# A change to a kernel

A Trainium2 kernel in raw Bass. Each change is traced through the code before it is run; then its result is given, and at the end why.

## The inputs

From the reference program:

~~~python
D_MODEL = 1024
BATCH = 1
SEQ = 256
DEPTH = 2
N_A_LAYERS = (DEPTH + 1) // 2
N_C_LAYERS = DEPTH // 2
D_FF = 4 * D_MODEL
EPS = 1e-6
NEG = -1e30
CONV_WIDTH = D_MODEL // 2
CONV_GROUPS = 8
CONV_K = 3
MLA_HEADS = 8
MLA_NOPE = 64
MLA_ROPE = 32
MLA_V = 64
MLA_KV_RANK = 256
MLA_Q_RANK = 3 * MLA_KV_RANK
ROPE_THETA = 10000.0
MLA_Q_BLOCK = 128
A_IN = 3 * CONV_WIDTH + MLA_Q_RANK + MLA_KV_RANK + MLA_ROPE
A_MIX = CONV_WIDTH + MLA_HEADS * MLA_V
NSA_HEADS = 16
NSA_GROUPS = 4
NSA_REP = NSA_HEADS // NSA_GROUPS
NSA_DH = 64
CMP_LEN = 32
CMP_STRIDE = 16
SLC_LEN = 64
N_SEL = 16
WINDOW = 512
NSA_Q_BLOCK = 32
FORCE_BONUS = 1e4
KV_W = NSA_GROUPS * NSA_DH
C_MIX = NSA_HEADS * NSA_DH
C_IN = C_MIX + 6 * KV_W + 3 * NSA_HEADS
CHUNK = 64
N_META = 16
PAD_FRONT = 128 - N_META
Q_BLOCK = 128
NORM_EPS = 1e-6
NEG_INF = -1e30
A_HEADS = 8
A_DIM = 64
IDX_HEADS = 8
IDX_DIM = 64
IDX_SCALE = (IDX_DIM ** -0.5) * (IDX_HEADS ** -0.5)
TOPK_MAX = 256
B_HEADS = 4
B_DK = 64
B_DV = 128
def setup_inputs(seed=0):
    out = dict(first_inputs(seed))
    for name, value in second_inputs(seed + 1).items():
        if name != "x":
            out[name + "_2"] = value
    return out
def setup_inputs(seed=0):
    import zlib
    import numpy as np
    out = dict(_drawn_inputs(seed))
    spreads = {}
    factors = {'a_q_norm': 6.515,
     'a_kv_norm': 4.178,
     'c_cmp_pe_k': 8.0,
     'rel_bias_2': 8.0,
     'norm_g_2': 3.895,
     'final_g_2': 2.878,
     'gla_gate_b_2': 5.421}
    for name, (base, spread) in spreads.items():
        noise = np.random.default_rng([zlib.crc32(name.encode()), seed]).standard_normal(out[name].shape)
        drawn = base * np.exp(spread * noise) if base else spread * noise
        out[name] = __import__('jax').numpy.asarray(drawn.astype(out[name].dtype))
    for name, factor in factors.items():
        out[name] = (out[name] * factor).astype(out[name].dtype)
    return out
~~~

## The kernel

This version passes the check below. Parts that the changes do not touch are left out, as marked.

~~~python
from collections import namedtuple
from contextlib import ExitStack
import numpy as np
import concourse.bass as bass
from concourse import mybir
F32 = mybir.dt.float32
F32R = mybir.dt.float32r
ALU = mybir.AluOpType
ACT = mybir.ActivationFunctionType
AX = mybir.AxisListType
P = 128
SEQ, D = 256, 1024
KD = D // P
# ... lines 14 to 17 left out
NEG = -1e30
# ... lines 19 to 21 left out
MLA_H, MLA_NOPE, MLA_ROPE, MLA_QD = 8, 64, 32, 96
CONV_W = 512
Q_RANK, KV_RANK = 768, 256
NSA_H, NSA_G, NSA_R, DH = 16, 4, 4, 64
CMP_LEN, CMP_STRIDE = 32, 16
N_CMP = (SEQ - CMP_LEN) // CMP_STRIDE + 1
CMP_PAD = 32
# ... lines 29 to 44 left out
X1 = slice(META, TT)
CHUNK_TILES = 16
RING = 3
HALF = CHUNK_TILES // 2
# ... lines 49 to 52 left out
    def tile(self, name, lead, rows, cols):
        self.tiles.append((name, lead, list(rows), list(cols)))
# ... lines 55 to 57 left out
    def ends(self, *group):
        self.end[group] = len(self.tiles)
# ... lines 60 to 77 left out
def weight_plan():
    plan = Plan()
    def feature_major(group, name, lead, col_sets, rows=None, n_rows=None, together=False, per=1):
        rows = list(range(n_rows)) if rows is None else rows
# ... lines 82 to 87 left out
        for m, cols in enumerate(col_sets):
# ... lines 89 to 102 left out
    def spans(start, n):
        return [range(start + P * i, start + P * i + P) for i in range(n)]
# ... lines 105 to 126 left out
    feature_major(("a_q",), "a_w_q_up", 0, [range(MLA_QD * h, MLA_QD * h + MLA_QD) for h in range(MLA_H)],
                  n_rows=Q_RANK, per=2)
# ... lines 129 to 132 left out
    mlp(0)
    kv = NSA_H * DH
# ... lines 135 to 146 stand in the diff
    feature_major(("b_first",), "w_in_ab_2", 0, [small] + spans(2048, 4), n_rows=D, together=True)
    feature_major(("b_aq",), "w_in_ab_2", 0, spans(0, 4), n_rows=D)
# ... lines 149 to 179 left out
PARAMS = {}
def param_plan():
    at = 0
# ... lines 183 to 193 left out
        at, n = PARAMS[name]
# ... lines 195 to 227 left out
    src = i.copy()
# ... lines 229 to 235 left out
    bias = -slopes[None, :, None] * (t[:, None, None] - centre[None, None, :])
    bias = np.where(end[None, None, :] <= t[:, None, None], bias, NEG)
# ... lines 238 to 288 left out
    at, places = 0, {}
# ... lines 290 to 293 left out
def pack_constants(c, places, total):
    out = np.zeros((P, total), np.float32)
    for name, a in c.items():
        at, n = places[name]
        out[:a.shape[0], at:at + n] = a
    return out
class Evacuations:
    def __init__(self):
        self.bank, self.done, self.before = {}, {}, {}
        self.n = {"dve": 0, "act": 0}
    def stage(self, banks, products):
        last = {}
        for i, (group, by, *place) in enumerate(products):
            b = place[0] if place else banks[i % len(banks)]
            self.n[by] += 1
            self.bank[group], self.done[group] = b, (by + "_evac", self.n[by])
            self.before[group] = last.get(b)
            last[b] = group
        return self
def evacuation_plan():
    def of(name, n, by):
        return [((name, i), by[i % len(by)]) for i in range(n)]
    dve, act = ["dve"], ["act"]
    e = Evacuations()
# ... lines 318 to 325 stand in the diff
            + of("b_iw", 1, dve) + of("b_dist", 2, act) + aq[2:4] + of("g_q", 2, dve) + of("g_k", 2, dve) + of("g_v", 3, act)
            + [kd[0], att[0], kd[1], att[1], ak[0], kd[2], att[2], kd[3], att[3], att[4], ak[1]] + of("g_new", N_CH - 1, dve)
            + ak[2:4] + of("g_out", GLA_H, act) + of("b_av", 3, act) + of("g_norm", GLA_H, dve)
            + [(gate, "dve", (3, 5)[n % 2]) for n, gate in enumerate(gates)])
    def at(name, i, by, b):
# ... lines 331 to 367 left out
        self.plan, self.banks = plan, banks
    def product(self, *group):
        name, value = self.plan.done[group]
        return self.all[name], value
    def emptied(self, *group):
        name, value = self.banks.done[group]
        return self.all[name], value
class Tiles:
    def __init__(self, nc, ctx, n_c1, n_c2, places, places2):
        def sb(name, shape, where=ctx, dtype=F32):
            return where.enter_context(nc.sbuf_tensor(name, shape, dtype))
        self.places, self.places2 = places, places2
        self.psum = ctx.enter_context(nc.psum_tensor("psum", [P, 8 * 512], F32))
# ... lines 381 to 384 left out
        self.ident = sb("identity", [P, P])
# ... lines 386 to 388 left out
        self.h_high = sb("operand_high", [P, KD, TT], dtype=F32R)
        self.h_low = sb("operand_low", [P, KD, TT], dtype=F32R)
        self.sq = sb("squares", [P, KD, TT])
        self.mT = sb("branch_out", [P, KD, TT])
        self.cols = sb("norm_columns", [P, 8])
        def units(name, own):
# ... lines 395 to 402 left out
        with ExitStack() as first:
            self.con = sb("constants", [P, n_c1 - P], first)
            with ExitStack() as own:
# ... lines 406 to 415 left out
                self.a_tmp = sb("a_tmp", [P, MLA_H, SEQ], own)
# ... lines 417 to 423 stand in the diff
                self.c_hv4 = sb("c_hidden_v", [64, NSA_G, NSA_R, CMP_PAD], own)
                self.c_kcz = sb("c_kc", [P, 2, NSA_G, N_CMP], own)
                self.c_vcb = sb("c_vc", [P, NSA_G, NSA_R, DH], own)
                self.c_kz = sb("c_k", [P, 2, 2, NSA_G, SEQ], own)
# ... lines 428 to 438 stand in the diff
            self.b_ikz = sb("b_ik", [P, 2, TT], own)
# ... lines 440 to 477 left out
            self.y_low = sb("y_low", [P, KD, SEQ], own, F32R)
# ... lines 479 to 492 left out
    def bank(self, b, n=1):
        return self.psum[:, 512 * b:512 * (b + n)]
    def const(self, name):
        at, n = self.places[name]
        return self.con[:, at:at + n]
    def const2(self, name):
        at, n = self.places2[name]
        return self.con2[:, at:at + n]
    def param(self, name):
        at, n = PARAMS[name]
        return self.par[:, at:at + n]
class Order:
    def __init__(self, engine, sem):
        self.engine, self.sem, self.n = engine, sem, 0
    def step(self, ins):
        ins.then_inc(self.sem, 1)
        self.n += 1
    def after(self):
        self.engine.wait_ge(self.sem, self.n)
RAWS, PROBS, TURNED = 2, 4, 2
COLS = [(0, P), (P, 3 * P)]
UC = K1 + K2 + META
A_UNITS, C_UNITS = MLA_H, 2 * NSA_H
C_FIRST = A_UNITS
# ... lines 517 to 522 left out
MIX = {name: n for n, name in enumerate(("c", "ab", "cd"))}
POST_BANK = {"a": 2, "mlp0": 1, "c": 2, "mlp1": 1}
POST = {name: n for n, name in enumerate(POST_BANK)}
PARTS = ((0, 1), (2, 3), (4, 5), (6,), (7,))
# ... lines 527 to 532 stand in the diff
    n = m // 2 if m < KD - 2 else m - 3
    return banks[n], slice((m % 2) * SEQ, (m % 2 + 1) * SEQ) if m < KD - 2 else slice(0, SEQ)
# ... lines 535 to 550 left out
        self.nc, self.t, self.s, self.plan, self.n = nc, t, s, plan, 0
# ... lines 552 to 562 left out
    def behind(self, *group):
        self.upto(self.plan.consumed[group] + SPLITS)
    def beyond(self, group, n):
        self.upto(self.plan.consumed_by(self.plan.end[group] + n) + SPLITS)
def scalar_program(nc, t, sig, x_d, params_d, const_d, const2_d):
    act, s = nc.scalar, sig.s
    bank = t.bank
    weights = WeightRounder(nc, t, s, sig.plan)
    own = Order(act, s.act_order)
    evacuated = [0]
    def emptied(ins, *group):
        evacuated[0] += 1
        assert sig.banks.done[group] == ("act_evac", evacuated[0]), group
        ins.then_inc(s.act_evac, 1)
    def bank_of(*group):
        return bank(sig.banks.bank[group])
    def wait_product(*group):
        weights.behind(*group)
        act.wait_ge(*sig.product(*group))
    def pairs(b, n=2):
        return b[:, 0:n * SEQ].rearrange("p (m n) -> p m n", m=n)
    def root(sums, width, y, tmp):
        own.step(act.activation(tmp, sums, ACT.Ln, bias=t.zero_one[:, 1:2], scale=1.0 / width))
        own.after()
        return act.activation(y, tmp, ACT.Exp, scale=-0.5)
# ... lines 588 to 614 left out
    def out_project(norm, n):
        for m in range(KD):
            if m < KD - 1:
                weights.behind("out", n, m)
            if m in PART_OF:
                act.wait_ge(*sig.product("out", n, m))
                post_square(PARTS[PART_OF[m]], bank(OUT_BANKS[PART_OF[m]]))
        post_root(norm)
    def mlp(layer, gain, before, last):
        hidden, relu, high, _ = t.mlp[layer]
        base, norm = 2 * FF_STEPS * layer, "mlp" + str(layer)
        round_first(norm, gain, X1, x_added(before), room_beyond(last, FF_STEP))
        def up(j):
            half = j % 2
            for pair in range(2):
# ... lines 630 to 635 left out
                if j >= 2 and pair == 0:
                    act.wait_ge(*sig.product("down", layer, j - 2, KD - 1))
                act.wait_ge(s.hidden_squared, n)
                act.copy(high[:, half, mine, :], hidden[:, half, mine, :]).then_inc(s.hidden_rounded, 1)
# ... lines 640 to 644 left out
        for m in range(KD):
            if m < KD - 2:
                weights.behind("down", layer, FF_STEPS - 1, m)
            if m in PART_OF:
# ... lines 649 to 657 stand in the diff
                    act.wait_ge(s.unit_turned, first + i - PROBS + 1)
                for n, (c0, c1) in enumerate(COLS):
                    ins = act.activation(prob[:, i % PROBS, c0:c1], raw[:, i % RAWS, c0:c1], ACT.Exp,
                                         bias=stat[:, i % PROBS, n:n + 1], accum_out=stat[:, i % PROBS, 2 + n:3 + n])
                ins.then_inc(s.unit_exped, 1)
            u = i - 3
            if 0 <= u < units:
# ... lines 665 to 670 stand in the diff
    def mixer_a():
        def ready(k):
# ... lines 673 to 681 left out
        def inner_norm(i, src, k0, n_t, width):
            act.activation(t.sq[:, 0:n_t, 0:SEQ], src[:, :, :], ACT.Square).then_inc(s.inner_squared, 1)
# ... lines 684 to 707 left out
        for k in range(4):
            act.copy(t.h_high[:, k, X1], t.a_yc[:, k, :]).then_inc(s.y_rounded, 1)
        def head_out(u):
            if u % 2:
                act.wait_ge(s.unit_weighed, u + 1)
                act.copy(t.h_high[:, 4 + u // 2, X1], bank(4 + u // 2 % 2)[:, 0:SEQ]).then_inc(s.y_rounded, 1)
        causal_units(0, A_UNITS, t.a_units, head_out)
        out_project("a", 0)
    def mixer_c():
        round_first("c", t.param("norm_mix_pre")[:, 8:16], X1, x_added("mlp0"), room_beyond(("down", 0, FF_STEPS - 1, KD - 1), 8))
        weights.behind("c_zk")
        wait_product("c_v")
        wait_columns("c")
# ... lines 721 to 727 stand in the diff
        for which in "kv":
            weights.behind("c_hid", which)
# ... lines 730 to 752 stand in the diff
        for i in (1, 2):
# ... lines 754 to 761 left out
    def head_root(kind, first, h, toks, tmp):
        act.wait_ge(s.norm_summed, first + h + 1)
        sums = bank_of(kind + "_norm", h)[:, 0:toks.stop - toks.start]
        root(sums, DV, t.sq[:, GLA_H + h, toks], t.mT[:, tmp + h, toks]).then_inc(s.norm_root, 1)
# ... lines 766 to 1008 left out
        self.nc, self.t, self.s, self.plan, self.n = nc, t, s, plan, 0
# ... lines 1010 to 1018 left out
    def behind(self, *group):
        self.upto(self.plan.consumed[group] + SPLITS)
    def beyond(self, group, n):
        self.upto(self.plan.consumed_by(self.plan.end[group] + n) + SPLITS)
def vector_program(nc, t, sig):
    dve, s = nc.vector, sig.s
    bank = t.bank
    weights = WeightSplitter(nc, t, s, sig.plan)
    own = Order(dve, s.dve_order)
    evacuated = [0]
    def emptied(ins, *group):
        evacuated[0] += 1
        assert sig.banks.done[group] == ("dve_evac", evacuated[0]), group
        ins.then_inc(s.dve_evac, 1)
    def bank_of(*group):
        return bank(sig.banks.bank[group])
    def wait_product(*group):
        weights.behind(*group)
        dve.wait_ge(*sig.product(*group))
    def pairs(b, n=2):
        return b[:, 0:n * SEQ].rearrange("p (m n) -> p m n", m=n)
# ... lines 1040 to 1052 left out
    def first_lows(norm, gain, toks, add, room=None):
# ... lines 1054 to 1069 left out
        for i, rows in tiles:
# ... lines 1071 to 1085 left out
        rstd = t.sq[:, KD - 2, X1]
# ... lines 1087 to 1091 left out
        rstd = t.mT[rows, 0, X1]
        return dve.tensor_tensor(dst, src, rstd if n is None else rstd[:, None, :].to_broadcast([rows.stop - rows.start, n, SEQ]), ALU.mult)
    def out_project(norm, n, gain):
        for m in range(KD):
            if m < KD - 1:
                weights.behind("out", n, m)
            if m in PART_OF:
                post_part(norm, PART_OF[m], bank(OUT_BANKS[PART_OF[m]]), gain)
        post_newton(norm)
    def mlp(layer, gain_pre, gain, before, last):
        hidden, relu, high, low = t.mlp[layer]
# ... lines 1103 to 1107 left out
        rstd = t.mT[:, 0, X1][:, None, :].to_broadcast([P, 2, SEQ])
        def up(j):
            half = j % 2
            for pair in range(2):
                weights.behind(*(("up", layer, 0) if j == 0 else ("up", layer, j, pair)))
                mine, n = slice(2 * pair, 2 * pair + 2), base + 2 * j + pair + 1
                dve.wait_ge(*sig.product(*(("up", layer, 0) if j == 0 else ("up", layer, j, pair))))
# ... lines 1115 to 1117 left out
                dve.tensor_tensor(low[:, half, mine, :], hidden[:, half, mine, :], high[:, half, mine, :].bitcast(F32),
                                  ALU.subtract).then_inc(s.hidden_split, 1)
# ... lines 1120 to 1124 left out
        for m in range(KD):
            if m < KD - 2:
                weights.behind("down", layer, FF_STEPS - 1, m)
# ... lines 1128 to 1134 stand in the diff
            own.step(dve.reciprocal(stat[:, u % PROBS, 4:6], stat[:, u % PROBS, 2:4]))
        def biased(u):
            scores = bank(u % 2)[:, 0:3 * P]
            dve.wait_ge(s.unit_scored, first + u + 1)
            if u >= RAWS:
                dve.wait_ge(s.unit_exped, first + u - RAWS + 1)
# ... lines 1141 to 1145 left out
        def tops(u):
            dve.wait_ge(s.unit_biased, first + u + 1)
# ... lines 1148 to 1156 left out
        for i in range(units + 4):
# ... lines 1158 to 1164 left out
                own.step(dve.tensor_tensor(place, place, gate(i - 2), ALU.mult))
            if i < units:
# ... lines 1167 to 1172 stand in the diff
        dve.wait_ge(s.y_rounded, n)
        dve.tensor_tensor(t.h_low[:, k, toks], src, t.h_high[:, k, toks].bitcast(F32), ALU.subtract).then_inc(s.y_low, 1)
    def mixer_a():
# ... lines 1176 to 1180 left out
        rstd, both = t.mT[:, 0, X1], t.mT[:, 2, X1]
# ... lines 1182 to 1195 left out
        def inner_norm(i, src, k0, n_t, gain, width):
            rstd = t.mT[:, 3, 0:SEQ]
# ... lines 1198 to 1273 left out
    def mixer_c():
# ... lines 1275 to 1286 left out
        for j, emb in enumerate(("pe_k", "pe_v")):
            for half in range(2):
                src = t.c_zT[:, j, :, 16 * half:16 * half + 16 * N_CMP].rearrange("p g (n l) -> p g n l", l=16)
                place = t.param(emb)[0:64, None, None, 16 * half:16 * half + 16].to_broadcast([64, NSA_G, N_CMP, 16])
                dve.tensor_tensor(t.c_blk[64 * half:64 * half + 64, j], src, place, ALU.add).then_inc(s.c_blocks, 1)
# ... lines 1292 to 1302 left out
        weights.behind("c_v")
# ... lines 1304 to 1321 stand in the diff
        own.step(dve.tensor_scalar(t.c_gel[:], t.c_gel[:], 0.5, None, ALU.mult))
        own.after()
# ... lines 1324 to 1372 stand in the diff
        dve.wait_ge(s.norm_root, first + h + 1)
# ... lines 1374 to 1379 left out
    def add_out(dst, src):
        dve.tensor_tensor(dst, src, dst, ALU.add).then_inc(s.sum_added, 1)
    def mixer_ab():
        dve.wait_ge(s.constants_2_loaded, 16)
        gain, rstd = t.param("norm_g")[:, 0:8], t.mT[:, 0, T2]
# ... lines 1385 to 1396 left out
        def queries(m):
            dve.wait_ge(*sig.product("b_aq", m))
            emptied(dve.tensor_tensor(t.b_aq[:, m, :], bank_of("b_aq", m)[:, 0:TT], rstd, ALU.mult), "b_aq", m)
# ... lines 1400 to 1613 left out
        gain, rstd = t.param("norm_g")[:, 8:16], t.mT[:, 0, X1]
# ... lines 1615 to 1781 left out
        rstd = t.mT[:, 0, X1]
# ... lines 1783 to 1796 left out
        self.nc, self.t, self.s, self.plan = nc, t, s, plan
        self.at, self.have = 0, 0
    def take(self, n=1):
        while self.plan.tiles[self.at] is None:
            self.at += 1
        half, k = divmod(self.at, HALF)
        assert k + n <= HALF
        if half >= self.have:
            self.nc.tensor.wait_ge(self.s.weights_split, half + 1)
            self.have = half + 1
        self.at += n
        cols = slice(k * P, (k + n) * P)
        return self.t.w_high[:, half % SPLITS, cols], self.t.w_low[:, half % SPLITS, cols]
    def finished(self, ins, *group):
        if group:
            assert self.plan.end[group] == self.at, group
        if self.at in self.plan.half_end:
            ins.then_inc(self.s.half_done, 1)
        elif group:
            ins.then_inc(self.s.part_done, 1)
def tensor_program(nc, t, sig):
    pe, s, plan = nc.tensor, sig.s, sig.plan
    bank = t.bank
    w = WeightReader(nc, t, s, plan)
    def matmul(out, lhs, rhs, start, stop):
        return pe.matmul(out, lhs, rhs, start=start, stop=stop, skip_group_check=True)
    def multiply(out, weight, x, start, stop):
        (wh, wl), (xh, xl) = weight, x
        matmul(out, wh, xh, start, False)
        matmul(out, wh, xl, False, False)
        return matmul(out, wl, xh, False, stop)
    def operand(ks, toks):
        return [(t.h_high[:, k, toks], t.h_low[:, k, toks]) for k in ks]
    def wait_free(*group):
        before = sig.banks.before[group]
        if before is not None:
            pe.wait_ge(*sig.emptied(*before))
    def wait_emptied(name, n):
        for i in range(n):
            pe.wait_ge(*sig.emptied(name, i))
# ... lines 1837 to 1839 left out
        for i, first, rows in tiles:
# ... lines 1841 to 1843 left out
        for _ in range(n):
            pe.matmul(bank(b)[:, 0:P], t.ones[:, :], t.ones[:, :], start=True, stop=True)
    def product(out, xs, group=(), before=None):
        for k, x in enumerate(xs):
            if before is not None:
                before(k)
            weight = w.take()
            ins = multiply(out, weight, x, k == 0, k == len(xs) - 1)
            w.finished(ins, *(group if k == len(xs) - 1 else ()))
    def project(name, n_tiles, xs, width, before=None):
        per = 512 // width
        for g in range((n_tiles + per - 1) // per):
            wait_free(name, g)
            b = bank(sig.banks.bank[name, g])
            n = min(per, n_tiles - g * per)
            for m in range(n):
                product(b[:, m * width:(m + 1) * width], xs, (name, g) if m == n - 1 else (), before)
# ... lines 1861 to 1866 left out
    def project_tokens(name, xs, firsts, n_cols, before=None):
        for i in range(len(firsts)):
            wait_free(name, i)
        per = (n_cols + P - 1) // P
# ... lines 1871 to 1881 left out
        ins = matmul(bank(PRE_BANK[norm])[:, 0:toks.stop - toks.start], t.ones[:, :], t.sq[:, k, toks], k == 0, k == KD - 2)
# ... lines 1883 to 1891 left out
    def post_stats(norm, m):
        if m < KD - 2:
            pe.wait_ge(s.post_paired, 3 * POST[norm] + m // 2 + 1)
        else:
            pe.wait_ge(s.post_squared, len(PARTS) * POST[norm] + PART_OF[m] + 1)
        ins = matmul(bank(POST_BANK[norm])[:, 0:SEQ], t.ones[:, :], t.sq[:, m, X1], m == 0, m == KD - 1)
        if m == KD - 1:
            ins.then_inc(s.post_summed, 1)
    def end_branch(norm):
        post_stats(norm, KD - 1)
        keep_clock(0, 8)
    def out_project(norm, n):
        def late(k):
            if k == KD - 2:
                post_stats(norm, KD - 2)
# ... lines 1907 to 1913 left out
    def mlp(layer):
        norm = "mlp" + str(layer)
        _, _, high, low = t.mlp[layer]
# ... lines 1917 to 1949 left out
            down(j)
# ... lines 1951 to 1966 stand in the diff
                ins = pe.transpose(bank(2 + u % 2)[:, blk * P:(blk + 1) * P], prob[:, u % PROBS, blk * P:(blk + 1) * P], t.ident[:, :])
            ins.then_inc(s.unit_turned, 1)
        def weigh(u):
            out, opens, closes = out_of(u)
            v0, v1 = values(u)
            pe.wait_ge(s.unit_copied, first + u + 1)
# ... lines 1973 to 1975 left out
        t_units = t.a_units if first == 0 else t.c_units
# ... lines 1977 to 1982 stand in the diff
                weigh(i - 4)
    def mixer_a():
        hk = operand(range(KD), X1)
# ... lines 1986 to 2024 left out
        def out_of(u):
            if u % 2 == 0 and u >= 4:
                pe.wait_ge(s.y_low, 4 + (u - 4) // 2 + 1)
# ... lines 2028 to 2031 left out
        pe.wait_ge(s.y_low, 8)
        out_project("a", 0)
    def mixer_c():
        hk = operand(range(KD), X1)
# ... lines 2036 to 2038 left out
        pre_stats("c", KD - 2, X1)
# ... lines 2040 to 2046 stand in the diff
            ins = pe.matmul(bank(sig.banks.bank["c_gates_turned", 0])[:, 48 * i:48 * i + 48], t.mT[0:48, 2, META + P * i:META + P * i + P],
                            t.ident[0:48, 0:48], start=True, stop=True)
        ins.then_inc(s.c_gates_turned, 1)
        pe.wait_ge(s.c_blocks, 4)
        for j, which in enumerate("kv"):
            wait_free("c_hid", j)
            parts = w.take(8)
            for l in range(16):
                for part in parts:
                    ins = pe.matmul(bank(sig.banks.bank["c_hid", j])[0:64, 0:NSA_G * N_CMP], part[:, DH * l:DH * l + DH].bitcast(F32),
# ... lines 2057 to 2110 stand in the diff
            wait_free("g_kd", c)
            b = bank(sig.banks.bank["g_kd", c])
# ... lines 2113 to 2154 left out
        hk = operand(range(KD), T2)
# ... lines 2156 to 2160 left out
        def unit(name, m, before=None):
# ... lines 2162 to 2298 left out
        hk, hq = operand(range(KD), T2), operand(range(KD), X1)
# ... lines 2300 to 2407 left out
        ys = [(t.y_high[:, k, :], t.y_low[:, k, :]) for k in range(KD)]
# ... lines 2409 to 2420 left out
        def late(k):
            if k == KD - 2:
                final_stats(KD - 2)
# ... lines 2424 to 2472 left out
        sig = Signals(nc, ctx, plan, evacuation_plan())
# ... lines 2474 to 2489 left out
    plan = weight_plan()
# ... lines 2491 to 2494 left out
        "weights": pack_weights(a, plan.tiles),
# ... lines 2496 to 2507 left out
~~~

## The check

Each version is built for the chip and then run in the instruction-level simulator with its race detector on. The run must end, and the outputs must be finite and agree with the reference within bounds. A version can fail by a data race, a semaphore race, a deadlock, NaN or inf, wrong values, a read of memory that it has not written, or a refusal by the build. The simulator fills memory that was never written with NaN and refuses most reads of bytes that still belong to an earlier tile. The race detector takes semaphore waits and drains, with what follows from them, as order. Queue order serves between TensorE's matmuls and transposes, except in the row-tile case below; on another engine it does not order a compute instruction's write after an earlier compute instruction's read, whatever the distance. It also counts as data races, when nothing orders them, two engines on one PSUM bank and 32-partition quadrant, reads included; two matmuls from different row tiles of one tiling mode into one bank and quadrant; and two Pool instructions in which different Q7 cores both read or both write the same 16 partitions, the cores being counted from each operand's start partition. A wait on an engine's compute instruction covers its earlier compute instructions. Most reads of SBUF or PSUM bytes last written under another tensor's name are refused, padding included.

## Change 1, to the kernel above

~~~diff
--- before.py
+++ after.py
@@ -135,12 +135,28 @@
     feature_major(("c_zk",), "c_w_in", 0, spans(kv, 4) + spans(kv + 512, 2) + spans(kv + 1024, 2), n_rows=D, together=True)
     token_major("c_v", "c_w_in", 0, list(range(kv + 768, kv + 1024)) + list(range(kv + 1280, kv + 1536)), D)
     feature_major(("c_gates",), "c_w_in", 0, [range(kv + 1536, kv + 1536 + 48)], n_rows=D)
-    feature_major(("c_q_first",), "c_w_in", 0, spans(0, 2), n_rows=D, per=2)
+    def c_queries(m):
+        feature_major(("c_q", m), "c_w_in", 0, [spans(0, 8)[m]], n_rows=D, together=True)
+    c_queries(0)
     for which in "kv":
         plan.tiles.extend([("cmp_w1", which, i) for i in range(8)])
         plan.ends("c_hid", which)
-    feature_major(("c_q",), "c_w_in", 0, spans(256, 6), n_rows=D, per=2)
-    feature_major(("out", 1), "c_w_out", 0, spans(0, 8), n_rows=D)
+    for m in range(1, KD):
+        c_queries(m)
+    def c_out(k, m):
+        plan.tile("c_w_out", 0, range(P * k, P * k + P), spans(0, 8)[m])
+        if k == KD - 1:
+            plan.ends("out", 1, m)
+    for k in range(KD - 1):
+        c_out(k, 0)
+        c_out(k, 1)
+    for k in range(KD):
+        c_out(k, 2)
+    c_out(KD - 1, 0)
+    c_out(KD - 1, 1)
+    for m in range(3, KD):
+        for k in range(KD):
+            c_out(k, m)
     mlp(1)
     ba = list(range(4168, 4184))
     small = list(range(2560, 2624)) + ba + ba + list(range(2624, 2632))
@@ -318,8 +334,10 @@
     e.stage(range(6), of("a_cq", 3, dve) + of("a_ckv", 1, dve) + of("a_kr", 1, dve)
             + of("a_gc", 2, dve) + of("a_u", 2, dve) + of("a_gb", 2, dve) + of("a_swap", 1, dve)
             + of("a_q", 4, ["dve", "act"]) + of("a_rope", 4, dve) + of("a_k", 2, dve) + of("a_v", 2, act))
-    e.stage((2, 0, 4, 5, 3, 1), of("c_z", 2, dve) + of("c_k", 2, dve) + of("c_v", 2, act) + of("c_gates", 1, dve)
-            + of("c_q_first", 1, dve) + of("c_hid", 2, dve) + of("c_gates_turned", 1, act) + of("c_q", 3, dve) + of("c_kc", 1, dve) + of("c_vc", 1, dve))
+    e.stage((2, 0, 4, 5, 3, 1), of("c_z", 2, dve) + of("c_k", 2, dve) + of("c_v", 2, act)
+            + [(("c_gates", 0), "dve", 6), (("c_q", 0), "dve", 2), (("c_hid", 0), "dve", 4), (("c_hid", 1), "dve", 5),
+               (("c_gates_turned", 0), "act", 6), (("c_q", 1), "dve", 3), (("c_kc", 0), "dve", 7), (("c_vc", 0), "dve", 7)]
+            + [(("c_q", m), "dve", 6 + m % 2) for m in range(2, KD)])
     aq, ak, kd, att = of("b_aq", 4, dve), of("b_ak", 4, dve), of("g_kd", N_CH - 1, act), of("g_att", N_CH, dve)
     gates = [(name, m) for name in ("b_gb", "b_ga") for m in range(4)]
     e.stage((2, 0, 4, 5, 3, 1, 6), of("b_small", 1, dve) + of("b_iq", 4, dve) + aq[0:2] + of("g_gate", 2, dve)
@@ -417,7 +435,9 @@
                 self.a_units = units("a", own)
             self.mlp[0] = mlp(0)
             with ExitStack() as own:
-                self.c_zT = sb("c_z", [64, 2, NSA_G, SEQ], own)
+                with ExitStack() as blocks:
+                    self.c_zT = sb("c_z", [64, 2, NSA_G, SEQ], blocks)
+                self.c_y_low = sb("c_y_low", [P, KD, SEQ], own, F32R)
                 self.c_blk = sb("c_blocks", [P, 2, NSA_G, N_CMP, 16], own)
                 self.c_hid = sb("c_hidden", [64, 2, NSA_G * N_CMP], own)
                 self.c_gel = sb("c_gelu", [64, 2, NSA_G * N_CMP], own)
@@ -428,11 +448,13 @@
                 self.c_val = sb("c_v", [P, 2, 2 * NSA_G * DH], own)
                 self.c_gates = sb("c_gates", [P, 2, 3 * NSA_H], own)
                 self.c_qT = sb("c_q", [P, KD, SEQ], own)
-                self.c_cs = sb("c_cmp_raw", [P, 2, NSA_H, N_CMP], own)
-                self.c_cst = sb("c_cmp_stat", [P, 2, NSA_H], own)
-                self.c_pc = sb("c_cmp_prob", [P, 2, NSA_H, CMP_PAD], own)
+                self.c_cs = sb("c_cmp_raw", [P, NSA_G, 2, NSA_R, N_CMP], own)
+                self.c_cst = sb("c_cmp_stat", [P, NSA_G, 2, NSA_R], own)
+                self.c_weight = sb("c_cmp_weight", [P, 2, NSA_H], own)
+                self.c_pc = sb("c_cmp_prob", [P, NSA_G, 2, NSA_R, CMP_PAD], own)
                 self.c_pct = sb("c_cmp_turned", [P, NSA_G, 2, P], own)
                 self.c_units = units("c", own)
+                self.c_y_high = sb("c_y_high", [P, KD, SEQ], own, F32R)
         self.con2 = sb("constants_2", [P, n_c2])
         self.mlp[1] = mlp(1)
         with ExitStack() as own:
@@ -527,6 +549,8 @@
 PART_OF = {part[-1]: n for n, part in enumerate(PARTS)}
 OUT_BANKS, DOWN_BANKS, FINAL_BANKS = (6, 7, 4, 5, 3), (4, 5, 6, 7, 3), (0, 1, 2, 3, 4)
 UP_BANKS = 3
+CMP_UNIT, CMP_COLS, CMP_N = 2, 3 * P, 2 * NSA_R * N_CMP
+C_OUT_AT = {25: 0, 26: 1, 27: 2, 28: 3, 29: 4, 30: 5, 33: 6}
 STICK_OUT = ((6, slice(0, SEQ)), (6, slice(SEQ, 2 * SEQ)), (7, slice(0, SEQ)), (4, slice(0, SEQ)))
 GATE_AT = (0, 1, 2, 3, 4, 5, 6, 7)
 def place_of(banks, m):
@@ -649,9 +673,11 @@
                 act.wait_ge(*sig.product("down", layer, FF_STEPS - 1, m))
                 post_square(PARTS[PART_OF[m]], bank(DOWN_BANKS[PART_OF[m]]))
         post_root(norm)
-    def causal_units(first, units, bufs, head_out):
+    def causal_units(first, units, bufs, head_out, between=None, turned_too=None):
         raw, prob, turned, stat = bufs
         for i in range(units + 4):
+            if between is not None:
+                between(i)
             if i < units:
                 act.wait_ge(s.unit_topped, first + i + 1)
                 if i >= PROBS:
@@ -665,6 +691,8 @@
                 act.wait_ge(s.unit_turned, first + u + 1)
                 if u >= TURNED:
                     act.wait_ge(s.unit_weighed, first + u - TURNED + 1)
+                if turned_too is not None:
+                    turned_too(u)
                 act.copy(turned[:, u % TURNED, :], bank(2 + u % 2)[:, 0:3 * P]).then_inc(s.unit_copied, 1)
             if i >= 4:
                 head_out(i - 4)
@@ -721,7 +749,7 @@
         for i in range(2):
             emptied(act.activation(t.c_val[:, i, :], bank_of("c_v", i), ACT.Copy, scale=t.cols[:, i:i + 1]), "c_v", i)
         weights.behind("c_gates", 0)
-        weights.behind("c_q_first", 0)
+        weights.behind("c_q", 0)
         act.wait_ge(s.c_gates_turned, 1)
         emptied(act.activation(t.c_gates[:, :, :], bank_of("c_gates_turned", 0)[:, 0:96].rearrange("p (i n) -> p i n", i=2),
                                ACT.Tanh, scale=0.5), "c_gates_turned", 0)
@@ -730,23 +758,28 @@
         act.wait_ge(s.c_gelu_in, 1)
         act.activation(t.c_gel[:], t.c_gel[:], ACT.Tanh, scale=float(np.sqrt(2.0 / np.pi))).then_inc(s.c_gelu_out, 1)
         act.preload_act_table_set("natural_log_exp_and_others")
-        for g in range(3):
-            weights.behind("c_q", g)
-        by_tile = t.c_cs[:, :, :, :].rearrange("p t h n -> p t (h n)")
-        act.wait_ge(s.c_cmp_topped, 1)
-        act.activation(by_tile, by_tile, ACT.Exp).then_inc(s.c_cmp_exped, 1)
+        weights.behind("c_q", 1)
+        def between(i):
+            g, at = divmod(i, 8)
+            if i % 4 == 0 and 4 <= i <= 24:
+                weights.behind("c_q", i // 4 + 1)
+            if i == 30:
+                weights.beyond(("c_q", KD - 1), HALF)
+            if g < NSA_G and at == CMP_UNIT + 1:
+                act.wait_ge(s.c_cmp_topped, g + 1)
+                by_tile = t.c_cs[:, g].rearrange("p t h n -> p (t h n)")
+                act.activation(by_tile, by_tile, ACT.Exp).then_inc(s.c_cmp_exped, 1)
+        def turned_too(u):
+            g, tile = u // 8, u % 8 - CMP_UNIT
+            if tile in (0, 1):
+                act.copy(t.c_pct[:, g, tile, :], bank(2 + u % 2)[:, CMP_COLS:CMP_COLS + P]).then_inc(s.c_cmp_copied, 1)
         def head_out(u):
-            if u == 0:
-                for tile in range(2):
-                    act.wait_ge(s.c_cmp_turned, tile + 1)
-                    act.copy(t.c_pct[:, :, tile, :], bank(6 + tile).rearrange("p (g q) -> p g q", g=NSA_G)).then_inc(s.c_cmp_copied, 1)
             if u % 4 == 3:
                 act.wait_ge(s.unit_weighed, C_FIRST + u + 1)
-                act.copy(t.h_high[:, u // 4, X1], bank(4 + u // 4 % 2)[:, 0:SEQ]).then_inc(s.y_rounded, 1)
-        causal_units(C_FIRST, C_UNITS, t.c_units, head_out)
-        act.wait_ge(s.y_low, 16)
+                act.copy(t.c_y_high[:, u // 4, :], bank(4 + u // 4 % 2)[:, 0:SEQ]).then_inc(s.y_rounded, 1)
+        causal_units(C_FIRST, C_UNITS, t.c_units, head_out, between, turned_too)
+        out_project("c", 1)
         act.dma_start(t.con2[:, :], const2_d).then_inc(s.constants_2_loaded, 16)
-        out_project("c", 1)
     def tokens_by_chunk(name, dst):
         wait_product(name)
         emptied(act.activation(dst[0:META, 0, :], bank_of(name, 0)[0:META], ACT.Copy, scale=t.cols[0:META, 0:1]), name, 0)
@@ -1128,7 +1161,7 @@
             if m in PART_OF:
                 post_part(norm, PART_OF[m], bank(DOWN_BANKS[PART_OF[m]]), gain)
         post_newton(norm)
-    def causal_units(first, units, bufs, bias, slope, gate, low):
+    def causal_units(first, units, bufs, bias, slope, gate, low, between=None):
         raw, prob, turned, stat = bufs
         def row_weights(u):
             dve.wait_ge(s.unit_exped, first + u + 1)
@@ -1167,6 +1200,8 @@
                 tops(i)
             if 0 <= i - 2 < units:
                 normalise(i - 2)
+            if between is not None:
+                between(i)
             if i >= 4:
                 low(i - 4)
     def y_low(n, k, toks, src):
@@ -1304,18 +1339,28 @@
         dve.wait_ge(*sig.product("c_gates", 0))
         emptied(dve.tensor_tensor(t.mT[0:48, 2, X1], bank_of("c_gates", 0)[0:48, 0:SEQ], t.mT[0:48, 0, X1], ALU.mult), "c_gates", 0)
         weights.behind("c_gates", 0)
-        rstd = t.mT[:, 0, X1][:, None, :].to_broadcast([P, 2, SEQ])
-        wait_product("c_q_first", 0)
-        emptied(dve.scalar_tensor_tensor(t.c_qT[:, 0:2, :], pairs(bank_of("c_q_first", 0)), DH ** -0.5, rstd, ALU.mult, ALU.mult), "c_q_first", 0)
+        def queries(m):
+            dve.wait_ge(*sig.product("c_q", m))
+            emptied(dve.scalar_tensor_tensor(t.c_qT[:, m, :], bank_of("c_q", m)[:, 0:SEQ], DH ** -0.5,
+                                             t.mT[:, 0, X1], ALU.mult, ALU.mult), "c_q", m)
+            weights.behind("c_q", m)
+        queries(0)
         for j, which in enumerate("kv"):
-            wait_product("c_hid", which)
+            dve.wait_ge(*sig.product("c_hid", which))
             emptied(dve.tensor_copy(t.c_hid[:, j, :], bank_of("c_hid", j)[0:64, 0:NSA_G * N_CMP]), "c_hid", j)
+            weights.behind("c_hid", which)
         dve.wait_ge(*sig.emptied("c_hid", 1))
         own.step(dve.tensor_tensor(t.c_gel[:], t.c_hid[:], t.c_hid[:], ALU.mult))
         own.after()
         own.step(dve.tensor_scalar(t.c_gel[:], t.c_gel[:], 0.044715, 1.0, ALU.mult, ALU.add))
         own.after()
         dve.tensor_tensor(t.c_gel[:], t.c_gel[:], t.c_hid[:], ALU.mult).then_inc(s.c_gelu_in, 1)
+        dve.wait_ge(*sig.emptied("c_gates_turned", 0))
+        own.step(dve.tensor_scalar(t.c_gates[:], t.c_gates[:], 0.5, 0.5, ALU.mult, ALU.add))
+        own.after()
+        for tile in range(2):
+            own.step(dve.tensor_scalar(t.c_weight[:, tile, :], t.c_gates[:, tile, 0:NSA_H], t.const("cmp_has")[:, tile:tile + 1], None,
+                                       ALU.mult))
         dve.wait_ge(s.c_gelu_out, 1)
         own.step(dve.scalar_tensor_tensor(t.c_gel[:], t.c_gel[:], 1.0, t.c_hid[:], ALU.add, ALU.mult))
         own.after()
@@ -1324,49 +1369,60 @@
         dve.tensor_copy(t.c_hv4[:, :, :, 0:N_CMP],
                         t.c_gel[:, 1, :].rearrange("p (g n) -> p g n", g=NSA_G)[:, :, None, :]
                         .to_broadcast([64, NSA_G, NSA_R, N_CMP])).then_inc(s.c_hid_out, 1)
-        dve.wait_ge(*sig.emptied("c_gates_turned", 0))
-        own.step(dve.tensor_scalar(t.c_gates[:], t.c_gates[:], 0.5, 0.5, ALU.mult, ALU.add))
-        for g in range(3):
-            wait_product("c_q", g)
-            emptied(dve.scalar_tensor_tensor(t.c_qT[:, 2 * g + 2:2 * g + 4, :], pairs(bank_of("c_q", g)), DH ** -0.5, rstd,
-                                             ALU.mult, ALU.mult), "c_q", g)
-        dve.wait_ge(s.c_projected, 1)
-        src = bank_of("c_kc", 0)[0:64, 0:60].rearrange("p (g n) -> p g n", g=NSA_G)
-        dve.tensor_copy(t.c_kcz[0:64, 0], src)
-        emptied(dve.tensor_copy(t.c_kcz[64:128, 1], src), "c_kc", 0)
-        dve.wait_ge(s.c_projected, 2)
-        for r in range(NSA_R):
-            rows = slice(CMP_PAD * r, CMP_PAD * r + CMP_PAD)
-            ins = dve.tensor_copy(t.c_vcb[rows, :, r, :], bank_of("c_vc", 0)[rows, 0:NSA_G * DH].rearrange("p (g d) -> p g d", g=NSA_G))
-        emptied(ins, "c_vc", 0)
-        n_all = NSA_H * N_CMP
-        by_tile = t.c_cs[:, :, :, :].rearrange("p t h n -> p t (h n)")
-        by_head = t.c_cs[:, :, :, :].rearrange("p t h n -> p (t h) n")
-        tops = t.c_cst[:, :, :].rearrange("p t h -> p (t h)")
-        spread_tops = tops[:, :, None].to_broadcast([P, 2 * NSA_H, N_CMP])
-        dve.wait_ge(s.c_cmp_scored, 1)
-        own.step(dve.tensor_tensor(by_tile, bank(6, 2).rearrange("p (t n) -> p t n", t=2)[:, :, 0:n_all],
-                                   t.const("cmp_bias").rearrange("p (t n) -> p t n", t=2), ALU.add))
-        own.after()
-        own.step(dve.tensor_reduce(tops, by_head, AX.X, ALU.max))
-        own.after()
-        dve.tensor_tensor(by_head, by_head, spread_tops, ALU.subtract).then_inc(s.c_cmp_topped, 1)
-        dve.wait_ge(s.c_cmp_exped, 1)
-        own.step(dve.tensor_reduce(tops, by_head, AX.X, ALU.add))
-        own.after()
-        own.step(dve.reciprocal(tops, tops))
-        own.after()
-        for tile in range(2):
-            own.step(dve.scalar_tensor_tensor(t.c_cst[:, tile, :], t.c_cst[:, tile, :], t.const("cmp_has")[:, tile:tile + 1],
-                                              t.c_gates[:, tile, 0:NSA_H], ALU.mult, ALU.mult))
-        own.after()
-        dve.tensor_tensor(t.c_pc[:, :, :, 0:N_CMP].rearrange("p t h n -> p (t h) n"), by_head, spread_tops,
-                          ALU.mult).then_inc(s.c_cmp_weighted, 1)
+        queries(1)
+        def compressed():
+            dve.wait_ge(s.c_projected, 2)
+            src = bank_of("c_kc", 0)[0:64, 0:60].rearrange("p (g n) -> p g n", g=NSA_G)
+            dve.tensor_copy(t.c_kcz[0:64, 0], src)
+            emptied(dve.tensor_copy(t.c_kcz[64:128, 1], src), "c_kc", 0)
+            for r in range(NSA_R):
+                rows = slice(CMP_PAD * r, CMP_PAD * r + CMP_PAD)
+                ins = dve.tensor_copy(t.c_vcb[rows, :, r, :], bank_of("c_vc", 0)[rows, 64:64 + NSA_G * DH].rearrange("p (g d) -> p g d", g=NSA_G))
+            emptied(ins, "c_vc", 0)
+        def of_group(g):
+            scores, tops = t.c_cs[:, g], t.c_cst[:, g]
+            by_head, tops = scores.rearrange("p t h n -> p (t h) n"), tops.rearrange("p t h -> p (t h)")
+            return scores.rearrange("p t h n -> p t (h n)"), by_head, tops, tops[:, :, None].to_broadcast([P, 2 * NSA_R, N_CMP])
+        def cmp_scores(g):
+            by_tile, by_head, tops, spread_tops = of_group(g)
+            n = NSA_R * N_CMP
+            dve.wait_ge(s.c_cmp_scored, g + 1)
+            own.step(dve.tensor_tensor(by_tile, bank(CMP_UNIT % 2)[:, CMP_COLS:CMP_COLS + CMP_N].rearrange("p (t n) -> p t n", t=2),
+                                       t.const("cmp_bias").rearrange("p (t n) -> p t n", t=2)[:, :, n * g:n * g + n], ALU.add))
+            own.after()
+            own.step(dve.tensor_reduce(tops, by_head, AX.X, ALU.max))
+            own.after()
+            dve.tensor_tensor(by_head, by_head, spread_tops, ALU.subtract).then_inc(s.c_cmp_topped, 1)
+        def cmp_weights(g):
+            _, by_head, tops, spread_tops = of_group(g)
+            dve.wait_ge(s.c_cmp_exped, g + 1)
+            own.step(dve.tensor_reduce(tops, by_head, AX.X, ALU.add))
+            own.after()
+            own.step(dve.reciprocal(tops, tops))
+            own.after()
+            own.step(dve.tensor_tensor(t.c_cst[:, g], t.c_cst[:, g], t.c_weight[:, :, NSA_R * g:NSA_R * g + NSA_R], ALU.mult))
+            own.after()
+            dve.tensor_tensor(t.c_pc[:, g, :, :, 0:N_CMP].rearrange("p t h n -> p (t h) n"), by_head, spread_tops,
+                              ALU.mult).then_inc(s.c_cmp_weighted, 1)
+        def between(i):
+            g, at = divmod(i, 8)
+            if i == 1:
+                compressed()
+            if i % 4 == 0 and 4 <= i <= 24:
+                queries(i // 4 + 1)
+            if i == 30:
+                weights.beyond(("c_q", KD - 1), HALF)
+            if g < NSA_G and at == CMP_UNIT:
+                cmp_scores(g)
+            if g < NSA_G and at == CMP_UNIT + 1:
+                cmp_weights(g)
         def low(u):
             if u % 4 == 3:
-                y_low(8 + u // 4 + 1, u // 4, X1, bank(4 + u // 4 % 2)[:, 0:SEQ])
+                dve.wait_ge(s.y_rounded, 8 + u // 4 + 1)
+                dve.tensor_tensor(t.c_y_low[:, u // 4, :], bank(4 + u // 4 % 2)[:, 0:SEQ], t.c_y_high[:, u // 4, :].bitcast(F32),
+                                  ALU.subtract).then_inc(s.y_low, 1)
         causal_units(C_FIRST, C_UNITS, t.c_units, t.const("distance"), lambda u: SLOPES[u // 2],
-                     lambda u: t.c_gates[:, :, NSA_H * (1 + u % 2) + u // 2], low)
+                     lambda u: t.c_gates[:, :, NSA_H * (1 + u % 2) + u // 2], low, between)
         out_project("c", 1, t.param("norm_mix_post")[:, 8:16])
     def head_scale(kind, first, h, toks, tmp):
         rstd, w = t.sq[:, GLA_H + h, toks], toks.stop - toks.start
@@ -1951,16 +2007,20 @@
         pe.wait_ge(s.up_relued, base + 2 * FF_STEPS)
         down(FF_STEPS - 1)
         end_branch(norm)
-    def causal_units(first, units, queries, keys, values, out_of):
+    def causal_units(first, units, queries, keys, values, out_of, between=None, scored_too=None, turned_too=None):
         def scores(u):
             if u >= 2:
                 pe.wait_ge(s.unit_biased, first + u - 1)
+            if scored_too is not None:
+                scored_too(u)
             q, k, b = queries(u), keys(u), bank(u % 2)
             pe.matmul(b[:, 0:P], q[:, 0:P], k[:, 0:P], start=True, stop=True)
             pe.matmul(b[:, P:3 * P], q[:, P:2 * P], k, start=True, stop=True).then_inc(s.unit_scored, 1)
         def turn(u):
             if u >= 2:
                 pe.wait_ge(s.unit_copied, first + u - 1)
+            if turned_too is not None:
+                turned_too(u)
             pe.wait_ge(s.unit_weighted, first + u + 1)
             prob = t_units[1]
             for blk in range(3):
@@ -1977,6 +2037,8 @@
         for i in range(units + 4):
             if i < units:
                 scores(i)
+            if between is not None:
+                between(i)
             if 0 <= i - 3 < units:
                 turn(i - 3)
             if 0 <= i - 4 < units:
@@ -2040,7 +2102,8 @@
         project_tokens("c_v", hk, (0, P), 512)
         turn_columns("c", ((0, META, P), (1, META + P, P)))
         project("c_gates", 1, hk, SEQ)
-        project("c_q_first", 2, hk, SEQ)
+        wait_free("c_q", 0)
+        product(bank(sig.banks.bank["c_q", 0])[:, 0:SEQ], hk, ("c_q", 0))
         wait_free("c_gates_turned", 0)
         pe.wait_ge(*sig.emptied("c_gates", 0))
         for i in range(2):
@@ -2057,54 +2120,94 @@
                                     t.c_blk[:, j, :, :, l].rearrange("p g n -> p (g n)"),
                                     start=l == 0 and part is parts[0], stop=l == 15 and part is parts[1])
             w.finished(ins, "c_hid", which)
-        project("c_q", 6, hk, SEQ)
-        wait_free("c_kc", 0)
-        pe.wait_ge(s.c_hid_out, 1)
-        pe.matmul(bank(sig.banks.bank["c_kc", 0])[0:64, 0:60], t.param("w2_k")[0:64], t.c_gel[:, 0, :],
-                  start=True, stop=True).then_inc(s.c_projected, 1)
-        wait_free("c_vc", 0)
-        for g in range(NSA_G):
-            ins = pe.matmul(bank(sig.banks.bank["c_vc", 0])[:, DH * g:DH * g + DH], t.c_hv4[:, g].rearrange("p r n -> p (r n)"),
-                            t.param("w2_v")[0:64], start=True, stop=True)
-        ins.then_inc(s.c_projected, 1)
-        wait_emptied("c_q", 3)
-        pe.wait_ge(*sig.emptied("c_q_first", 0))
-        pe.wait_ge(*sig.emptied("c_kc", 0))
-        pe.wait_ge(s.columns_copied, MIX["c"] + 1)
-        for tile in range(2):
-            for j in range(NSA_H // 2):
-                ins = pe.matmul(bank(6 + tile)[:, 2 * N_CMP * j:2 * N_CMP * (j + 1)], t.c_qT[:, j, P * tile:P * tile + P],
-                                t.c_kcz[:, :, 2 * j // NSA_R, :], start=True, stop=True)
-        ins.then_inc(s.c_cmp_scored, 1)
+        wait_free("c_q", 1)
+        product(bank(sig.banks.bank["c_q", 1])[:, 0:SEQ], hk, ("c_q", 1))
         wait_emptied("c_k", 2)
         wait_emptied("c_v", 2)
-        pe.wait_ge(*sig.emptied("c_vc", 0))
+        wait_emptied("c_hid", 2)
+        wait_emptied("c_q", 2)
+        def compress():
+            wait_free("c_kc", 0)
+            pe.wait_ge(s.c_hid_out, 1)
+            pe.wait_ge(s.columns_copied, MIX["c"] + 1)
+            pe.matmul(bank(7)[0:64, 0:60], t.param("w2_k")[0:64], t.c_gel[:, 0, :], start=True, stop=True).then_inc(s.c_projected, 1)
+            for g in range(NSA_G):
+                ins = pe.matmul(bank(7)[:, 64 + DH * g:64 + DH * g + DH], t.c_hv4[:, g].rearrange("p r n -> p (r n)"),
+                                t.param("w2_v")[0:64], start=True, stop=True)
+            ins.then_inc(s.c_projected, 1)
+        def scored_too(u):
+            g, at = divmod(u, 8)
+            if at == CMP_UNIT + 2:
+                pe.wait_ge(s.c_cmp_topped, g + 1)
+            if at != CMP_UNIT:
+                return
+            if g == 0:
+                pe.wait_ge(*sig.emptied("c_kc", 0))
+                pe.wait_ge(*sig.emptied("c_vc", 0))
+            pe.wait_ge(*sig.emptied("c_q", 2 * g + 1))
+            for tile in range(2):
+                for j in (2 * g, 2 * g + 1):
+                    first = CMP_COLS + NSA_R * N_CMP * tile + 2 * N_CMP * (j % 2)
+                    ins = pe.matmul(bank(u % 2)[:, first:first + 2 * N_CMP], t.c_qT[:, j, P * tile:P * tile + P], t.c_kcz[:, :, g, :],
+                                    start=True, stop=True)
+            ins.then_inc(s.c_cmp_scored, 1)
+        def turned_too(u):
+            g, tile = u // 8, u % 8 - CMP_UNIT
+            if tile in (0, 1):
+                pe.wait_ge(s.c_cmp_weighted, g + 1)
+                pe.transpose(bank(2 + u % 2)[:, CMP_COLS:CMP_COLS + P], t.c_pc[:, g, tile].rearrange("p h n -> p (h n)"), t.ident[:, :])
+        def query_part(m, k):
+            if k == 0:
+                wait_free("c_q", m)
+            for x in (k, k + 1):
+                ins = multiply(bank(6 + m % 2)[:, 0:SEQ], w.take(), hk[x], x == 0, x == KD - 1)
+                w.finished(ins, *(("c_q", m) if x == KD - 1 else ()))
+        ys = [(t.c_y_high[:, k, :], t.c_y_low[:, k, :]) for k in range(KD)]
+        def out_part(k):
+            if k == 0:
+                pe.wait_ge(*sig.emptied("c_q", KD - 2))
+            pe.wait_ge(s.y_low, 8 + k + 1)
+            for m in range(2):
+                ins = multiply(bank(6)[:, SEQ * m:SEQ * m + SEQ], w.take(), ys[k], k == 0 and m == 0, k == KD - 1)
+                w.finished(ins, *(("out", 1, m) if k == KD - 1 else ()))
+        def between(i):
+            if i < 24:
+                query_part(2 + i // 4, 2 * (i % 4))
+            if i == 1:
+                compress()
+            if i in C_OUT_AT:
+                out_part(C_OUT_AT[i])
         def out_of(u):
             j = u // 4
             out = bank(4 + j % 2)
-            if u == 0:
-                pe.wait_ge(s.c_cmp_weighted, 1)
-                for tile in range(2):
-                    for g in range(NSA_G):
-                        ins = pe.transpose(bank(6 + tile)[:, P * g:P * g + P],
-                                           t.c_pc[:, tile, NSA_R * g:NSA_R * g + NSA_R, :].rearrange("p h n -> p (h n)"), t.ident[:, :])
-                    ins.then_inc(s.c_cmp_turned, 1)
-                pe.wait_ge(s.c_cmp_copied, 2)
-            if u % 4 == 0:
-                if j >= 2:
-                    pe.wait_ge(s.y_low, 8 + j - 1)
+            if u % 4 == 0 and j >= 2:
+                pe.wait_ge(s.y_low, 8 + j - 1)
+            if u % 4 == 3:
                 g = j // 2
+                pe.wait_ge(s.c_cmp_copied, 2 * g + 2)
                 matmul(out[:, 0:SEQ], t.c_vcb[:, g, 2 * (j % 2):2 * (j % 2) + 2, :].rearrange("p r d -> p (r d)"),
-                       t.c_pct[:, g].rearrange("p t q -> p (t q)"), True, False)
+                       t.c_pct[:, g].rearrange("p t q -> p (t q)"), False, False)
             odd = (u // 2) % 2
-            return out[64 * odd:64 * odd + 64, 0:SEQ], False, u % 4 == 3
+            return out[64 * odd:64 * odd + 64, 0:SEQ], u % 2 == 0, u % 4 == 3
         def values(u):
             c = NSA_G * DH * (u % 2) + DH * (u // 2 // NSA_R)
             return t.c_val[:, 0, c:c + DH], t.c_val[:, 1, c:c + DH]
         causal_units(C_FIRST, C_UNITS, lambda u: t.c_qT[:, u // 4, :], lambda u: t.c_kz[:, u % 2, (u // 2) % 2, u // 2 // NSA_R, :],
-                     values, out_of)
-        pe.wait_ge(s.y_low, 16)
-        out_project("c", 1)
+                     values, out_of, between, scored_too, turned_too)
+        def last_rows(k):
+            if k == KD - 1:
+                pe.wait_ge(s.y_low, 16)
+        def late(k):
+            if k == KD - 2:
+                post_stats("c", KD - 2)
+        for m in range(2, KD):
+            b, cols = place_of(OUT_BANKS, m)
+            product(bank(b)[:, cols], ys, ("out", 1, m), last_rows if m == 2 else late if m == KD - 1 else None)
+            if m == 2:
+                out_part(KD - 1)
+            if m in (3, 5, 6):
+                post_stats("c", {3: 0, 5: 2, 6: 4}[m])
+        end_branch("c")
     def linear_attention():
         def turn(c):
             cols, n = slice(CH_AT[c], CH_AT[c] + CH_N[c]), CH_N[c]
~~~

### Trace

1. Hunks in order.
 - Weight plan: `c_q_first`/`c_q` become ("c_q", m), 8 tiles each. `out` 1 is reordered.
 - Evacuation plan: explicit banks 6, 2, 4, 5, 6, 3, 7, 7, then 6 + m%2.
 - SBUF: `c_y_low` over `c_zT`'s place, `c_weight`, `c_y_high`; `c_cs`, `c_cst`, `c_pc` become group-major.
 - Constants `CMP_UNIT`, `CMP_COLS`, `CMP_N`, `C_OUT_AT`.
 - ACT: `between`, `turned_too`, y into `c_y_high`, `con2` DMA after `out_project`.
 - DVE: per-m queries, `compressed`, `cmp_scores`, `cmp_weights`, new `low`.
 - PE: the same hooks, `query_part`, `out_part`, `out_of` opening by unit, explicit output product.

2. Does the tile order match consumption? Each c_q is 8 tiles, one half; `take(8)` for c_hid needs a multiple of 8, and shifting c_hid by 8 keeps that residue. Output plan: (k,0),(k,1) for k=0..6, eight tiles of m=2, then (7,0),(7,1), then m=3. PE issues out_part 0..6 at i=25..30 and 33, then product m=2, then `out_part(KD - 1)`, then m=3. The ends are 22, 23 and 24 tiles in for m=2, 0, 1, and `finished` sees the same counts. It matches.

3. Are evacuation counts in order? DVE runs c_gates, queries(0), c_hid 0/1, queries(1), then c_kc, c_vc at i=1, and queries(2) at i=4. The stage lists this order. ACT keeps c_v, c_v, c_gates_turned. The asserts hold.

4. Can weight supply deadlock? Let c_q 0 be half H; then c_hid k/v are H+1/H+2, c_q m is H+2+m, and output halves follow H+9. SPLITS' value is in left-out lines; `half % SPLITS` indicates rotating buffers, and two are taken. `behind(c_q,1)` supplies H+5, enough for PE trips i=0..7. At i=4 both engines do `behind(c_q,2)`, whose half ended at PE i=3, giving H+6 for i=8. At i=24, c_q 7 (ended at i=23) gives H+11, enough for tiles through i=33. At i=30, `beyond` needs H+10 finished; out_part(3) did that at i=28. It gives H+12 for m=2 and out_part(7). Then `behind("out",1,0)` needs H+11 finished, at m=2 k=1, and gives H+13 for m=3. No cycle.

5. Are banks safe at first use? `c_gates` takes bank 6 without a predecessor, and on PE only the bank 7 work waits directly on `columns_copied`. `turn_columns`' bank is in left-out lines; the verdict cannot rest on it. c_q 0 follows c_z 0 in bank 2; c_hid follows c_k in 4 and 5; c_q 1 follows c_v 0 in 3. Before the units, the waits on c_k, c_v, c_hid and two c_q cover banks 0..5. Bank 7 holds kc columns 0..59 and vc columns 64..319; DVE waits `c_projected` 2. c_q 3 starts at i=4 and waits for c_vc emptied. It closes.

6. Can DVE read bank 0 compressed scores during unit matmuls? At u=2 PE writes columns 384..503, then the unit scores. DVE calls cmp_scores only after biased(2), which waits `unit_scored`. PE returns at u=4, behind unit 2's bias and `c_cmp_topped` 1; the topped increment follows the PSUM read through `own.after()`. The same bank at u=10, 18, 26 repeats this with g+1.

7. Transposes: u=8g+2 and 8g+3 write columns 384..511 of banks 2 and 3 after the wait for unit u-2's copy. ACT waits `unit_turned`, copies c_pct, then the unit; the next `unit_copied` wait covers both copies. The c_pct wait is 2g+2 at u=8g+3 and 8g+7; ACT makes those copies at trips 8g+5 and 8g+6, while weigh(8g+3) comes at trip 8g+7. No loop: ACT exponentiates at i=3 after DVE's i=2, and DVE weights at i=3.

8. Do queries arrive before use? c_q m is emptied at DVE i=4(m-1). Scores u=4m wait for unit u-2's bias, issued later on DVE, so it is covered. Compressed g waits c_q 2g+1: u=26 waits c_q 7, emptied at i=24. DVE's late reads use `t.mT[:, 0, X1]`; printed unit code writes only its own buffers. PE's hk stays in h_high/h_low, because y now goes to `c_y_high`/`c_y_low`.

9. Does opening by unit break sums? The PSUM page of the Trainium skill says first_mm clears bits for the bank over the written quadrants. u%4==0 opens partitions 0..63, u%4==2 opens 64..127: different quadrants. At u%4==3 the full 128-partition compressed product adds onto bits both openings set. Weigh's matmul lines are left out; turned columns 0..255 against v0 cover all queries. Old mixer_c passed False always, so the flag is newly used there.

10. Do out m=0 and m=1 share bank 6 correctly? Only k=0, m=0 starts. m=1's first matmul finds clear bits and overwrites columns 256..511; later k add. No other start touches bank 6 in between, and c_q 6 was waited for. m=2's bank 7 was cleared by the c_q 7 wait at u=26; y_low 16 covers banks 4 and 5, and the final unit_copied wait covers 2 and 3.

11. Aliasing: c_zT and c_y_low are both 2*4*256*4 = 8192 bytes per partition. DVE's c_zT reads increment `c_blocks`, PE waits 4, and DVE later waits PE products before writing c_y_low; ordered. Every c_y slice is written before its read. The con2 DMA follows ACT's wait for the last output product, so PE has finished c_y and DVE its constants.

12. New layouts: c_cs group slice [P,2,4,15]; bias slice 60g..60g+60; weight slice 4g..4g+4; transposed rows 32r+n match c_vcb rows. c_pc pads rest on an unprinted fill. c_weight is written after `own.after()` on c_gates, and later `own.after()` covers its read. `t.c_pc` and `t.c_cs` have no leftover printed four-dimensional use. The c allocations sum to roughly 84 KB with about 8 KB growth; the full total cannot be formed.

13. Forecast: no fault follows from the printed lines. The riskiest new access is DVE's read of compressed scores in bank 0 beside unit scores, closed by the `unit_scored` wait in biased before `between` and by PE's `c_cmp_topped` wait at `CMP_UNIT + 2`. Doubt remains over the columns' bank and the fill. A pass is expected.

Verdict before the run: it passes the check (chance of passing: 80 in 100).

### Result

The version passed the check. It also gave the right result on a Trainium2 chip.

## Why change 1 passed

A near version failed with a data race:

~~~text
PsumBankConflict: PSUM bank conflict (core 0): DVE READ(psum) and the earlier PE WRITE(psum) both use PSUM bank 7, partitions 0-31, and nothing orders them: the earlier instruction is PE instruction #2935 and engine DVE is only synchronized with PE instructions through #2931.
Prior Instruction I-5481 :  PE Matmult out=[dt.float32@psum_set+3840:[[4096, 128], [1, 64]]] in=[dt.float32@params_set+212:[[694, 64], [1, 64]], dt.float32@c_hidden_v_set+384:[[512, 64], [1, 128]]] start_tensor_calc=True stop_tensor_calc=True tile_size=(64, 128) tile_position=(0, 0)  update:S[c_projected]++1
[cut]
~~~

From that version to this one (the hunks that bear on the fault; 15 others are left out):

~~~diff
--- before.py
+++ after.py
@@ -1370,9 +1372,8 @@
         queries(1)
         def compressed():
-            dve.wait_ge(s.c_projected, 1)
+            dve.wait_ge(s.c_projected, 2)
             src = bank_of("c_kc", 0)[0:64, 0:60].rearrange("p (g n) -> p g n", g=NSA_G)
             dve.tensor_copy(t.c_kcz[0:64, 0], src)
             emptied(dve.tensor_copy(t.c_kcz[64:128, 1], src), "c_kc", 0)
-            dve.wait_ge(s.c_projected, 2)
             for r in range(NSA_R):
                 rows = slice(CMP_PAD * r, CMP_PAD * r + CMP_PAD)
~~~

The change puts `c_kc` and `c_vc` both in bank 7: columns 0..59, and `64 + DH * g` onwards. PE issues one matmul for the keys and four for the values, back to back. DVE's first copy must therefore wait for all five, although it reads only the keys.

The line that keeps this right is `dve.wait_ge(s.c_projected, 2)` at the top of `compressed()`. The second increment rides on the last value matmul.

The near version had `dve.wait_ge(s.c_projected, 1)` there, with the wait for 2 after the key copies. Its message names PE #2935, output `psum_set+3840`. Since 3840 - 7*512 = 256 = 64 + 64*3, this is the value matmul of g = 3. DVE was synchronized only through #2931, four matmuls earlier, so the key matmul. The DVE read is most likely the first `c_kcz` copy; the message does not name its line.

The rule is in the message and on the PSUM page: two engines may not use one bank and quadrant at once, even at disjoint columns. In the kernel before the change, the stage order gives `c_kc` bank 4 and `c_vc` bank 5, so a wait for 1 was enough.

The near version also differed in 15 hunks that are not printed. The message shown reports only this pair, so it says nothing about the rest of that version.

The trace in hindsight. Step 5 decided it: both column ranges in bank 7 and "DVE waits `c_projected` 2". It states the wait without naming the conflict that a wait for 1 would leave. Step 6, ranked riskiest, also holds: the scores end at column 503, and unit 4 waits for `c_cmp_topped` 1. 

Steps 4 (the value of SPLITS, what `consumed` counts), 5 (the bank of `turn_columns`), 9 (weigh's matmuls) and 12 (the fill of the `c_pc` padding) rested on left-out lines. For this version the simulator run settles the doubts about the columns' bank and the fill, and the separate chip run gave the right result.

To carry over. When two matmul results that had separate PSUM banks are moved into one bank and quadrant, and PE issues them back to back with no wait for the first read between them, check that the first read by another engine waits for the last matmul of both, not only for the one whose columns it reads.
